# A change to a kernel

A Trainium2 kernel in Tile for eight cores. Each change is traced through the code before it is run; then its result is given, and at the end why.

## The inputs

From the reference program:

~~~python
D_MODEL = 1024
BATCH = 1
SEQ = 1024
DEPTH = 1
GRID_W = 64
CTX_LEN = 256
N_HEADS = 8
N_KV_HEADS = 2
HEAD_DIM = 128
Q_PER_KV = N_HEADS // N_KV_HEADS
ATTN_WIDTH = N_HEADS * HEAD_DIM
KV_WIDTH = N_KV_HEADS * HEAD_DIM
WINDOW = 128
BLOCK = 128
ROPE_THETA = 10000.0
D_RNN = D_MODEL
N_LRU_BLOCKS = 16
LRU_BLOCK = D_RNN // N_LRU_BLOCKS
LRU_C = 8.0
LRU_CONV_W = 4
LRU_CONV_LEFT = 2
N_DIRS = 2
D_FF = 3 * D_MODEL
FFN_CONV_W = 3
N_MOD = 6
EPS = 1e-6
NEG_INF = -1e30
IN_SPLITS = (D_RNN, D_RNN, ATTN_WIDTH, KV_WIDTH, KV_WIDTH, D_MODEL, D_MODEL)
D_IN = sum(IN_SPLITS)
kernel_name = 'hybrid_rglru_swa_convffn_prefix_dit'
_drawn_inputs = setup_float32
def setup_float32(seed: int = 0) -> dict:
    key = jax.random.key(0)
    ks = jax.random.split(key, 32)
    def nrm(k, shape, scale):
        return jax.random.normal(k, shape, jnp.float32) * scale
    u = jax.random.uniform(ks[14], (DEPTH, N_DIRS, D_RNN), jnp.float32, 0.9, 0.999)
    a0 = u ** (1.0 / LRU_C)
    return {
        'x': nrm(ks[0], (BATCH, SEQ, D_MODEL), 1.0),
        'c': nrm(ks[1], (BATCH, D_MODEL), 1.0),
        'ctx': nrm(ks[2], (BATCH, CTX_LEN, D_MODEL), 1.0),
        'c_ctx': nrm(ks[3], (D_MODEL,), 1.0),
        'w_mod': nrm(ks[4], (DEPTH, D_MODEL, N_MOD * D_MODEL), 0.5 * D_MODEL ** -0.5),
        'b_mod': nrm(ks[5], (DEPTH, N_MOD * D_MODEL), 0.02),
        'norm1_w': 1.0 + nrm(ks[6], (DEPTH, D_MODEL), 0.02),
        'w_in': nrm(ks[7], (DEPTH, D_MODEL, D_IN), D_MODEL ** -0.5),
        'lru_conv_w': nrm(ks[8], (DEPTH, LRU_CONV_W, D_RNN), LRU_CONV_W ** -0.5),
        'lru_conv_b': nrm(ks[9], (DEPTH, D_RNN), 0.02),
        'gate_a_w': nrm(ks[10], (DEPTH, N_DIRS, N_LRU_BLOCKS, LRU_BLOCK, LRU_BLOCK), LRU_BLOCK ** -0.5),
        'gate_a_b': nrm(ks[11], (DEPTH, N_DIRS, D_RNN), 0.02),
        'gate_x_w': nrm(ks[12], (DEPTH, N_DIRS, N_LRU_BLOCKS, LRU_BLOCK, LRU_BLOCK), LRU_BLOCK ** -0.5),
        'gate_x_b': nrm(ks[13], (DEPTH, N_DIRS, D_RNN), 0.02),
        'lru_lambda': jnp.log(a0) - jnp.log1p(-a0),
        'sink_logit': nrm(ks[15], (DEPTH, N_HEADS), 0.5),
        'w_o_rnn': nrm(ks[16], (DEPTH, D_RNN, D_MODEL), D_RNN ** -0.5),
        'w_o_attn': nrm(ks[17], (DEPTH, ATTN_WIDTH, D_MODEL), ATTN_WIDTH ** -0.5),
        'w_out': nrm(ks[18], (DEPTH, D_MODEL, D_MODEL), D_MODEL ** -0.5),
        'norm2_w': 1.0 + nrm(ks[19], (DEPTH, D_MODEL), 0.02),
        'w_up': nrm(ks[20], (DEPTH, D_MODEL, 2 * D_FF), D_MODEL ** -0.5),
        'ffn_conv_w': nrm(ks[21], (DEPTH, FFN_CONV_W, 2 * D_FF), FFN_CONV_W ** -0.5),
        'ffn_conv_b': nrm(ks[22], (DEPTH, 2 * D_FF), 0.02),
        'w_down': nrm(ks[23], (DEPTH, D_FF, D_MODEL), D_FF ** -0.5),
        'final_norm_w': 1.0 + nrm(ks[24], (D_MODEL,), 0.02),
    }
def setup_float32(seed=0):
    import zlib
    import numpy as np
    out = dict(_drawn_inputs(seed))
    spreads = {}
    factors = {'ctx': 2.918,
     'norm1_w': 6.571,
     'gate_a_b': 21.744,
     'gate_x_b': 8.0,
     'sink_logit': 8.0,
     'norm2_w': 8.0,
     'ffn_conv_b': 8.0,
     'final_norm_w': 8.028}
    for name, (base, spread) in spreads.items():
        noise = np.random.default_rng([zlib.crc32(name.encode()), seed]).standard_normal(out[name].shape)
        drawn = base * np.exp(spread * noise) if base else spread * noise
        out[name] = __import__('jax').numpy.asarray(drawn.astype(out[name].dtype))
    for name, factor in factors.items():
        out[name] = (out[name] * factor).astype(out[name].dtype)
    return out
def setup_inputs():
    return {k: jnp.asarray(v).astype(jnp.bfloat16) for k, v in setup_float32(0).items()}
~~~

## The kernel

This version passes the check below.

~~~python
import numpy as np
import concourse.bass as bass
from concourse import mybir
from concourse.libnrt import PhysicalAddress, get_dma_mask_from_physical, logical_to_physical_core_id
BF = mybir.dt.bfloat16
F32 = mybir.dt.float32
OP = mybir.AluOpType
AF = mybir.ActivationFunctionType
AX = mybir.AxisListType
CORES = ("core_a", "core_b", "hbm")
GROUPS = [list(range(8))]
NEG = -1e30
EPS = 1e-6
def input_shard_spec():
    return {
        "x": (None, CORES, None),
        "ctx": (None, CORES, None),
        "c": (None, CORES),
        "c_ctx": (CORES,),
        "w_mod": (None, CORES, None),
        "lru_conv_w": (None, None, CORES),
        "lru_conv_b": (None, CORES),
        "gate_a_w": (None, None, CORES, None, None),
        "gate_a_b": (None, None, CORES),
        "gate_x_w": (None, None, CORES, None, None),
        "gate_x_b": (None, None, CORES),
        "lru_lambda": (None, None, CORES),
        "sink_logit": (None, CORES),
    }
def _consts():
    ident = np.eye(128, dtype=np.float32)
    perm = np.zeros((128, 128), np.float32)
    for m in range(128):
        partner = m + 32 if (m // 32) % 2 == 0 else m - 32
        perm[partner, m] = 1.0
    i = np.arange(128)[:, None]
    j = np.arange(128)[None, :]
    mprev = np.where(j >= i, 0.0, NEG)
    mnext = np.where(j <= i, 0.0, NEG)
    inv = 10000.0 ** (-np.arange(0, 64, 2, dtype=np.float64) / 64.0)
    t = np.arange(1024)
    cos = np.zeros((128, 1024))
    sin = np.zeros((128, 1024))
    for p in range(128):
        pos = (t // 64) if p < 64 else (t % 64)
        ang = pos * inv[p % 32]
        cos[p] = np.cos(ang)
        sin[p] = np.sin(ang) * (1.0 if (p // 32) % 2 == 0 else -1.0)
    cs = np.zeros((2, 128, 64))
    for k, full in enumerate((cos, sin)):
        cs[k, 0:64, 0:16] = full[0:64, ::64]
        cs[k, 64:128] = full[64:128, 0:64]
    return np.concatenate([ident, perm, mprev, mnext, cs[0], cs[1], cos, sin], axis=1)
def _bc(ap, n):
    dims = [list(d) for d in ap.ap]
    return bass.AP(tensor=ap.tensor, offset=ap.offset, ap=[dims[0], [0, n]] + dims[1:])
def kernel(tc, ins, outs):
    nc = tc.nc
    from ml_dtypes import bfloat16
    cst_d = nc.inline_tensor(_consts().astype(bfloat16), name="cst")
    E = mybir.EngineType
    with (
        tc.sbuf_pool(name="base", bufs=1) as base,
        tc.psum_pool(name="ps", bufs=2) as ps,
        tc.manual_schedule(engines={E.PE, E.Activation, E.DVE, E.SP, E.Pool}),
    ):
        _body(tc, nc, ins, outs, cst_d, base, ps)
def _body(tc, nc, ins, outs, cst_d, base, ps):
    V, S, G, T = nc.vector, nc.scalar, nc.gpsimd, nc.tensor
    dma = nc.sync.dma_start
    sc_q = float(128 ** -0.5)
    SYNC = mybir.DependencyInfo(mybir.DependencyClass.Sync, mybir.DependencyReason.DATA)
    def after(d, inst):
        tc.add_manual_dep(d.ins, inst.ins.name, SYNC, reason="pace the load")
        return d
    def carve(ap):
        return ap.rearrange("p (a b) -> p a b", a=8)
    def mm(nm="mm"):
        return ps.tile([128, 512], F32, name=nm, tag="mm", bufs=4)
    def big(nm="S"):
        return ps.tile([128, 1024], F32, name=nm, tag="S", bufs=2)
    def send(cc, sem, d, s, **pat):
        inc = cc.remote_dma_broadcast_einops(d, s, remote_sem=cc.sems[sem], **pat)
        cc.wait_inc(cc.sems[sem], inc, acquire=[d])
    AG = dict(repeat="R p f -> S p R f")
    A2A = dict(rearrange="R p S f -> S p R f")
    cst = base.tile([128, 640], BF, name="cst_sb")
    rope = base.tile([128, 2, 1024], BF, name="rope")
    ident, perm = cst[:, 0:128], cst[:, 128:256]
    mprev, mnext = cst[:, 256:384], cst[:, 384:512]
    cosT, sinT = rope[:, 0], rope[:, 1]
    csO = base.tile([128, 2, 128], BF, name="csO")
    hxT = base.tile([128, 8, 1280], BF, name="hxT")
    xg_ = base.tile([128, 10240], BF, name="xg", tag="xg")
    xg = xg_[:, 0:8192].rearrange("p (j r f) -> p j r f", j=4, r=8)
    xgc = xg_[:, 8192:10240].rearrange("p (r f) -> p r f", r=8)
    xo = base.tile([128, 1024], BF, name="xo")
    xoT = base.tile([128, 8, 128], BF, name="xoT")
    w5 = base.tile([128, 5, 8, 128], BF, name="w5", tag="w5")
    wkv = base.tile([128, 8, 512], BF, name="wkv")
    wor = base.tile([128, 8, 1024], BF, name="wor", tag="wor")
    woa = base.tile([128, 8, 1024], BF, name="woa", tag="woa")
    wup = base.tile([128, 8, 2, 384], BF, name="wup")
    wmod2 = base.tile([128, 4096], BF, name="wmod2")
    fnA = base.tile([128, 512], BF, name="fnA")
    prA = base.tile([128, 56], F32, name="prA")
    prB = base.tile([128, 11], F32, name="prB")
    prC = base.tile([128, 32], F32, name="prC")
    mod1 = base.tile([128, 16, 2], F32, name="mod1")
    mod2 = base.tile([128, 32], F32, name="mod2")
    s1 = base.tile([128, 8, 2], F32, name="s1")
    s2 = base.tile([128, 8], F32, name="s2")
    g1h = base.tile([128, 8], F32, name="g1h")
    onesb = base.tile([128, 128], BF, name="onesb")
    onec = base.tile([128, 1], F32, name="onec")
    epsc = base.tile([128, 1], F32, name="epsc")
    dum = base.tile([128, 1], F32, name="dum")
    sinkb = base.tile([128, 1], BF, name="sinkb")
    c1 = base.tile([128, 2], F32, name="c1")
    nc1 = base.tile([128, 2], F32, name="nc1")
    gb_h = base.tile([128, 4], F32, name="gb_h")
    cdiag = base.tile([128, 4, 128], BF, name="cdiag")
    gw = base.tile([128, 4, 128], BF, name="gw")
    sh2b = base.tile([128, 8], BF, name="sh2b")
    prowB = base.tile([11, 128], BF, name="prowB")
    prowC = base.tile([32, 128], BF, name="prowC")
    p2s = base.tile([128, 32], F32, name="p2s")
    p2g = base.tile([128, 8, 32], F32, name="p2g")
    sil = base.tile([128, 2], BF, name="sil")
    negB = base.tile([128, 6], F32, name="negB")
    bup = base.tile([128, 6], F32, name="bup")
    early_cm = tc.sbuf_pool(name="early", bufs=1)
    early = early_cm.__enter__()
    cc2 = early.tile([128, 2], BF, name="cc2")
    wmod1 = early.tile([128, 2048], BF, name="wmod1")
    cx = early.tile([32, 1024], BF, name="cx")
    prowA = early.tile([56, 128], BF, name="prowA")
    w_in = ins["w_in"]
    dma(out=xo[:], in_=ins["x"][0])
    S.dma_start(out=cc2[:, 0:1], in_=ins["c"][:, :].rearrange("a b -> b a"))
    S.dma_start(out=cc2[:, 1:2], in_=ins["c_ctx"][:].unsqueeze(1))
    dma(out=cx[:], in_=ins["ctx"][0])
    dma(out=wmod1[:], in_=ins["w_mod"][0, :, 0:2048])
    dma(out=cst[:], in_=cst_d[:, 0:640])
    pid = nc.sync.partition_id()
    def load_w(slot, off):
        return dma(out=w5[:, slot], in_=w_in[0, :, bass.ds(off, 128)].rearrange("(k p) c -> p k c", p=128))
    load_w(0, pid * 128)
    dma(out=prowA[0:8, :], in_=ins["norm1_w"][0].rearrange("(k p) -> k p", p=128))
    dma(out=prowA[8:56, :], in_=ins["b_mod"][0].rearrange("(k p) -> k p", p=128))
    dma(out=prowB[0:4, :], in_=ins["lru_conv_w"][0])
    dma(out=prowB[4:5, :], in_=ins["lru_conv_b"][:, :])
    dma(out=prowB[5:7, :], in_=ins["gate_a_b"][0])
    dma(out=prowB[7:9, :], in_=ins["gate_x_b"][0])
    dma(out=prowB[9:11, :], in_=ins["lru_lambda"][0])
    V.memset(onec[:], 1.0)
    V.memset(epsc[:], EPS)
    V.memset(onesb[:], 1.0)
    G.memset(gw[:], 0.0)
    th = early.tile([128, 2], F32, name="th")
    junk = early.tile([128, 1024], BF, name="junk")
    junk2 = early.tile([32, 1024], BF, name="junk2")
    ssq = early.tile([128, 2], F32, name="ssq")
    rstd = early.tile([128, 2], F32, name="rstd")
    S.activation(dum[:], onec[:], AF.Exp)
    V.tensor_scalar(th[:], cc2[:], -80.0, None, OP.max)
    S.activation(th[:], th[:], AF.Exp, scale=-1.0)
    S.activation(dum[:], onec[:], AF.Sqrt)
    V.scalar_tensor_tensor(junk[:], xo[:], 1.0, xo[:], OP.mult, OP.mult, accum_out=ssq[:, 0:1])
    V.tensor_scalar(th[:], th[:], 1.0, None, OP.add)
    V.reciprocal(th[:], th[:])
    V.tensor_tensor(sil[:], th[:], cc2[:], OP.mult)
    S.activation(rstd[:, 0:1], ssq[:, 0:1], AF.Sqrt, scale=1.0 / 1024, bias=epsc[:])
    S.activation(junk2[:], cx[:], AF.Square, accum_out=ssq[0:32, 1:2])
    S.activation(rstd[0:32, 1:2], ssq[0:32, 1:2], AF.Sqrt, scale=1.0 / 1024, bias=epsc[0:32, :])
    pm1 = mm("pm1")
    for ct in range(16):
        T.matmul(pm1[:, 2 * ct:2 * ct + 2], wmod1[:, 128 * ct:128 * ct + 128], sil[:], start=True, stop=True)
    p1s = early.tile([128, 32], F32, name="p1s")
    p1g = early.tile([128, 8, 32], F32, name="p1g")
    dgx = early.tile([128, 128], BF, name="dgx")
    dgc = early.tile([32, 32], BF, name="dgc")
    V.reciprocal(rstd[:, 0:1], rstd[:, 0:1])
    V.tensor_scalar(dgx[:], ident, rstd[:, 0:1], None, OP.mult)
    V.tensor_copy(p1s[:], pm1[:, 0:32])
    front = tc.collective(replica_groups=GROUPS, shared_outs=[p1g[:], xg_[:]], sems=6)
    cc = front.__enter__()
    send(cc, 0, p1g[:], p1s[:], **AG)
    xs = early.tile([128, 8, 128], BF, name="xs")
    xsc = early.tile([128, 8, 32], BF, name="xsc")
    for j in range(4):
        p = mm("xt")
        for kk in range(2):
            k = 2 * j + kk
            T.matmul(p[:, 128 * kk:128 * kk + 128], xo[:, 128 * k:128 * k + 128], dgx[:], start=True, stop=True)
        dst = xs[:, 2 * j:2 * j + 2, :].rearrange("p k f -> p (k f)")
        if j % 2 == 0:
            V.tensor_copy(dst, p[:, 0:256])
        else:
            S.copy(dst, p[:, 0:256])
    V.reciprocal(rstd[0:32, 1:2], rstd[0:32, 1:2])
    V.tensor_scalar(dgc[:], ident[0:32, 0:32], rstd[0:32, 1:2], None, OP.mult)
    pxc = big("pxc")
    for k in range(8):
        T.matmul(pxc[:, 32 * k:32 * k + 32], cx[:, 128 * k:128 * k + 128], dgc[:], start=True, stop=True)
    S.copy(xsc[:].rearrange("p k f -> p (k f)"), pxc[:, 0:256])
    def send_x(j):
        send(cc, 1 + j, xg[:, j], xs[:, 2 * j:2 * j + 2, :].rearrange("p k f -> p (k f)"), **AG)
    send_x(0)
    send_x(1)
    send(cc, 5, xgc, xsc[:].rearrange("p k f -> p (k f)"), **AG)
    send_x(2)
    send_x(3)
    front.__exit__(None, None, None)
    def spread_table(k):
        small = cst[:, 512 + 64 * k:576 + 64 * k]
        lo, hi = small[0:64, 0:16], small[64:128, :]
        G.tensor_copy(rope[0:64, k, :].rearrange("p (a b) -> p a b", a=16),
                      bass.AP(tensor=lo.tensor, offset=lo.offset, ap=[list(lo.ap[0]), [1, 16], [0, 64]]))
        G.tensor_copy(rope[64:128, k, :].rearrange("p (a b) -> p a b", a=16),
                      bass.AP(tensor=hi.tensor, offset=hi.offset, ap=[list(hi.ap[0]), [0, 16], [1, 64]]))
    spread_table(0)
    spread_table(1)
    pt = mm("ptA")
    T.transpose(pt[:].bitcast(BF)[:, 0:56], prowA[:, :], ident[0:56, 0:56])
    V.tensor_copy(prA[:], pt[:].bitcast(BF)[:, 0:56])
    n1w, bmod, n2w = prA[:, 0:8], prA[:, 8:56], prC[:, 24:32]
    V.tensor_reduce(mod1[:].rearrange("p a b -> p (a b)"), p1g[:].rearrange("p r f -> p f r"), AX.X, OP.add)
    for j in range(2):
        V.tensor_tensor(mod1[:, :, j], mod1[:, :, j], bmod[:, 0:16], OP.add)
        es = V.scalar_tensor_tensor(s1[:, :, j], mod1[:, 8:16, j], 1.0, n1w, OP.add, OP.mult)
    after(load_w(2, pid * 128 + 1024), es)
    for h in range(2):
        dma(out=wkv[:, 4 * h:4 * h + 4, :],
            in_=w_in[0, 512 * h:512 * h + 512, 3072:3584].rearrange("(k p) c -> p k c", p=128))
    for g, nm in ((0, "gate_a_w"), (1, "gate_x_w")):
        for b in range(2):
            dma(out=gw[64 * b:64 * b + 64, g::2, 64 * b:64 * b + 64],
                in_=ins[nm][0, :, b].rearrange("d c e -> c d e"))
    load_w(1, pid * 128 + 2048)
    dma(out=csO[:], in_=cst_d[:, 640:2688].rearrange("p (a c) -> p a c", a=2)[:, :, bass.ds(pid * 128, 128)])
    load_w(3, pid * 128 + 3584)
    load_w(4, pid * 128 + 4608)
    for h in range(2):
        dma(out=wup[:, :, h, :],
            in_=ins["w_up"][0, :, bass.ds(pid * 384 + 3072 * h, 384)].rearrange("(k p) c -> p k c", p=128))
    for h in range(2):
        for w in range(3):
            fr = ins["ffn_conv_w"][0, w, bass.ds(pid * 384 + 3072 * h, 384)]
            o = 9 * h + 3 * w
            dma(out=prowC[o:o + 3, :], in_=fr.rearrange("(c p) -> c p", p=128))
        if h == 0:
            dma(out=prowC[24:32, :], in_=ins["norm2_w"][0].rearrange("(k p) -> k p", p=128))
        fb = ins["ffn_conv_b"][0, bass.ds(pid * 384 + 3072 * h, 384)]
        dma(out=prowC[18 + 3 * h:21 + 3 * h, :], in_=fb.rearrange("(c p) -> c p", p=128))
    dma(out=sinkb[:], in_=bass.AP(tensor=ins["sink_logit"], offset=0, ap=[[0, 128], [1, 1]]))
    px = mm("px")
    pxb = px[:].bitcast(BF)
    for k in range(8):
        T.transpose(pxb[:, 128 * k:128 * k + 128], xo[:, 128 * k:128 * k + 128], ident)
    S.copy(xoT[:].rearrange("p k q -> p (k q)"), pxb)
    ptB = mm("ptB")
    T.transpose(ptB[:].bitcast(BF)[:, 0:11], prowB[:, :], ident[0:11, 0:11])
    warm = mm("warm")
    for _ in range(2):
        T.matmul(warm[:], ident, cst[:, 0:512], start=True, stop=True)
    prx, prc = big("prx"), mm("prc")
    def mod_x(k):
        j, kk = k // 2, k % 2
        V.tensor_scalar(hxT[:, k, 0:1024].rearrange("p (r t) -> p r t", r=8), xg[:, j, :, 128 * kk:128 * kk + 128],
                        s1[:, k, 0:1], mod1[:, k, 0:1], OP.mult, OP.add)
        for c_ in range(2):
            T.matmul(prx[:, 512 * c_:512 * c_ + 512], w5[:, 0, k, :], hxT[:, k, 512 * c_:512 * c_ + 512],
                     start=(k == 0), stop=(k == 7))
    def mod_c(k, on_act=False):
        dst, src = hxT[:, k, 1024:1280].rearrange("p (r t) -> p r t", r=8), xgc[:, :, 32 * k:32 * k + 32]
        if on_act:
            S.activation(dst, src, AF.Identity, scale=s1[:, k, 1:2], bias=mod1[:, k, 1:2])
        else:
            V.tensor_scalar(dst, src, s1[:, k, 1:2], mod1[:, k, 1:2], OP.mult, OP.add)
        T.matmul(prc[:, 0:256], w5[:, 0, k, :], hxT[:, k, 1024:1280], start=(k == 0), stop=(k == 7))
    for k in range(4):
        mod_x(k)
    V.tensor_copy(prB[:], ptB[:].bitcast(BF)[:, 0:11])
    cvb = prB[:, 4:5]
    lam = prB[:, 9:11]
    t_a = early.tile([128, 2], F32, name="t_a")
    t_b = early.tile([128, 2], F32, name="t_b")
    V.tensor_scalar(t_a[:], lam, -1.0, None, OP.mult)
    V.tensor_tensor(t_b[:], t_a[:], lam, OP.max)
    S.activation(t_b[:], t_b[:], AF.Exp, scale=-1.0)
    S.activation(t_b[:], t_b[:], AF.Ln, bias=onec[:])
    S.activation(dum[:], onec[:], AF.Gelu_apprx_tanh)
    for d in range(2):
        V.tensor_scalar(gb_h[:, 2 * d:2 * d + 1], prB[:, 5 + d:6 + d], 0.5, None, OP.mult)
        V.tensor_scalar(gb_h[:, 2 * d + 1:2 * d + 2], prB[:, 7 + d:8 + d], 0.5, None, OP.mult)
    for k in range(4):
        G.tensor_scalar(cdiag[:, k, :], ident, prB[:, k:k + 1], None, OP.mult)
    for k in range(4):
        mod_c(k)
    for k in range(4, 6):
        mod_x(k)
    for k in range(4, 8):
        mod_c(k, k > 5)
    for k in range(6, 8):
        mod_x(k)
    hso = base.tile([128, 8, 160], BF, name="hso")
    for k in range(8):
        G.tensor_scalar(hso[:, k, 0:128], xs[:, k, :], s1[:, k, 0:1], mod1[:, k, 0:1], OP.mult, OP.add)
        G.tensor_scalar(hso[:, k, 128:160], xsc[:, k, :], s1[:, k, 1:2], mod1[:, k, 1:2], OP.mult, OP.add)
    V.scalar_tensor_tensor(t_a[:], t_a[:], 0.0, t_b[:], OP.max, OP.add)
    V.tensor_scalar(c1[:], t_a[:], 4.0, None, OP.mult)
    V.tensor_scalar(nc1[:], t_a[:], -4.0, None, OP.mult)
    early_cm.__exit__(None, None, None)
    mid_cm = tc.sbuf_pool(name="mid", bufs=1, reuse_waits="tile")
    mid = mid_cm.__enter__()
    rxp = mid.tile([128, 1286], BF, name="rxp", tag="rxp")
    for lo, hi in ((0, 2), (258, 261), (1285, 1286)):
        V.memset(rxp[:, lo:hi], 0.0)
    V.tensor_copy(rxp[:, 2:258], prc[:, 0:256])
    V.tensor_copy(rxp[:, 261:773], prx[:, 0:512])
    S.copy(rxp[:, 773:1285], prx[:, 512:1024])
    CH = ((0, 512), (512, 512), (1024, 256))
    xc = mid.tile([128, 1536], BF, name="xc")
    qc = mid.tile([128, 1024], BF, name="qc")
    gl = mid.tile([128, 1024], BF, name="gl")
    qss = []
    def q_chunk(c_):
        if not qss:
            qss.append(mid.tile([128, 1286], BF, name="qs", tag="rxp"))
        qs = qss[0]
        sl = slice(512 * c_, 512 * c_ + 512)
        p = mm("pq")
        for k in range(8):
            T.matmul(p[:], w5[:, 1, k, :], hxT[:, k, sl], start=(k == 0), stop=(k == 7))
        return p
    def q_trig(c_, p):
        qs = qss[0]
        sl = slice(512 * c_, 512 * c_ + 512)
        V.tensor_tensor(qc[:, sl], p[:], cosT[:, sl], OP.mult)
        V.tensor_tensor(qs[:, sl], p[:], sinT[:, sl], OP.mult)
    def rg_chunk(c_):
        sl = slice(512 * c_, 512 * c_ + 512)
        p = mm("rg")
        for k in range(8):
            T.matmul(p[:], w5[:, 2, k, :], hxT[:, k, sl], start=(k == 0), stop=(k == 7))
        S.activation(gl[:, sl], p[:], AF.Gelu_apprx_tanh)
    def conv1d(lo, n):
        o = 0 if lo == 1024 else 259 + lo
        p = mm("cv")
        for k in range(4):
            T.matmul(p[:, 0:n], cdiag[:, k, :], rxp[:, o + k:o + k + n], start=(k == 0), stop=(k == 3))
        if lo == 1024:
            S.activation(xc[:, 0:256], p[:, 0:256], AF.Identity, bias=cvb)
            V.tensor_copy(xc[:, 1280:1536], xc[:, 0:256])
        else:
            V.tensor_scalar(xc[:, 256 + lo:256 + lo + n], p[:, 0:n], cvb, None, OP.add)
    rr = [None, None]
    ii = [None, None]
    aa = [None, None]
    tt = [None, None]
    ss = [None, None]
    def gate(d, g):
        xo_ = 256 * d
        if g == 0:
            rr[d] = dst = mid.tile([128, 1280], F32, name=f"r{d}", tag=f"r{d}")
        else:
            ii[d] = dst = mid.tile([128, 1280], BF, name=f"i{d}")
        pa, pb = big("gS"), mm("gm")
        for c_ in range(2):
            T.matmul(pa[:, 512 * c_:512 * c_ + 512], gw[:, 2 * d + g, :], xc[:, xo_ + 512 * c_:xo_ + 512 * c_ + 512],
                     start=True, stop=True)
        T.matmul(pb[:, 0:256], gw[:, 2 * d + g, :], xc[:, xo_ + 1024:xo_ + 1280], start=True, stop=True)
        bias = gb_h[:, 2 * d + g:2 * d + g + 1]
        S.activation(dst[:, 0:1024], pa[:], AF.Tanh, scale=0.5, bias=bias)
        S.activation(dst[:, 1024:1280], pb[:, 0:256], AF.Tanh, scale=0.5, bias=bias)
    def decay(d):
        aa[d] = mid.tile([128, 1280], F32, name=f"a{d}")
        tt[d] = mid.tile([128, 1280], BF, name=f"t{d}")
        S.activation(aa[d][:], rr[d][:], AF.Exp, scale=nc1[:, d:d + 1], bias=nc1[:, d:d + 1])
        S.activation(tt[d][:], rr[d][:], AF.Tanh, scale=c1[:, d:d + 1], bias=c1[:, d:d + 1])
    def inject_sq(d):
        ss[d] = mid.tile([128, 1280], BF, name=f"s{d}")
        (V, G)[d].tensor_tensor(ss[d][:], aa[d][:], aa[d][:], OP.mult)
    def inject(d):
        V.tensor_scalar(ss[d][:], ss[d][:], 1.0, None, OP.add)
        return V.tensor_tensor(ss[d][:], ss[d][:], tt[d][:], OP.mult)
    xis = [None, None]
    def gated_mult(d):
        xis[d] = mid.tile([128, 1280], BF, name=f"xi{d}", tag="xi")
        G.tensor_tensor(xis[d][:], ii[d][:], xc[:, 256 * d:256 * d + 1280], OP.mult)
    def gated_add(d):
        G.tensor_tensor(ii[d][:], xis[d][:], xc[:, 256 * d:256 * d + 1280], OP.add)
    def load_sq(w, nm, h):
        return dma(out=w[:, 4 * h:4 * h + 4, :],
                   in_=ins[nm][0, 512 * h:512 * h + 512, :].rearrange("(k p) c -> p k c", p=128))
    rg_chunk(0)
    conv1d(*CH[2])
    conv1d(*CH[0])
    conv1d(*CH[1])
    gate(0, 0)
    gate(0, 1)
    gated_mult(0)
    gated_add(0)
    rg_chunk(1)
    gate(1, 0)
    gate(1, 1)
    S.activation(dum[:], onec[:], AF.Exp)
    pkk, pvv = mm("pkk"), mm("pvv")
    for hd in range(2):
        for k in range(8):
            T.matmul(pkk[:, 160 * hd:160 * hd + 160], wkv[:, k, 128 * hd:128 * hd + 128], hso[:, k, :],
                     start=(k == 0), stop=(k == 7))
    for k in range(8):
        T.matmul(pvv[:, 0:256], hso[:, k, 0:128], wkv[:, k, 256:512], start=(k == 0), stop=(k == 7))
    for hd in range(2):
        for k in range(8):
            T.matmul(pvv[:, 256 + 32 * hd:288 + 32 * hd], wkv[:, k, 256 + 128 * hd:384 + 128 * hd], hso[:, k, 128:160],
                     start=(k == 0), stop=(k == 7))
    kvt = mid.tile([128, 2, 320], BF, name="kvt")
    kc_ = mid.tile([128, 2, 2, 128], BF, name="kc_")
    V.tensor_copy(kvt[:, :, 0:160], pkk[:, 0:320].rearrange("p (h f) -> p h f", h=2))
    for hd in range(2):
        for a_ in range(2):
            V.tensor_tensor(kc_[:, a_, hd, :], kvt[:, hd, 0:128], csO[:, a_, :], OP.mult)
    pk = mm("pk")
    for hd in range(2):
        T.matmul(pk[:, 128 * hd:128 * hd + 128], ident, kc_[:, 0, hd, :], start=True, stop=False)
        T.matmul(pk[:, 128 * hd:128 * hd + 128], perm, kc_[:, 1, hd, :], start=False, stop=True)
    V.tensor_copy(kvt[:, :, 160:288], pvv[:, 0:256].rearrange("p (h f) -> p h f", h=2))
    V.tensor_copy(kvt[:, :, 288:320], pvv[:, 256:320].rearrange("p (h f) -> p h f", h=2))
    V.tensor_copy(kvt[:, :, 0:128], pk[:, 0:256].rearrange("p (a b) -> p a b", a=2))
    kvs = mid.tile([128, 8, 320], BF, name="kvs", tag="kvs")
    for hd in range(2):
        ekv = V.tensor_copy(kvs[:, 4 * hd:4 * hd + 4, :], _bc(kvt[:, hd, :], 4))
    kvr = mid.tile([128, 8, 320], BF, name="kvr")
    land = base.tile([128, 8, 512], BF, name="land", tag="wkv")
    land = land[:].rearrange("p a b -> p (a b)")
    gabT = land[:, 0:2048].rearrange("p (s g f) -> p s g f", s=8, g=2)
    yrT = carve(land[:, 2048:3072])
    yaT = carve(land[:, 3072:4096])
    middle = tc.collective(replica_groups=GROUPS, shared_outs=[kvr[:], p2g[:], land], sems=5)
    cc = middle.__enter__()
    send(cc, 0, kvr[:], kvs[:], **A2A)
    after(dma(out=wmod2[:], in_=ins["w_mod"][0, :, 2048:6144]), ekv)
    load_sq(wor, "w_o_rnn", 0)
    qT = mid.tile([128, 1024], BF, name="qT")
    vct = mid.tile([128, 8, 32], BF, name="vct")
    decay(0)
    gated_mult(1)
    inject_sq(0)
    q_trig(0, q_chunk(0))
    inject(0)
    decay(1)
    pq1 = q_chunk(1)
    inject_sq(1)
    gated_add(1)
    V.tensor_copy(vct[:], kvr[:, :, 288:320])
    load_sq(wor, "w_o_rnn", 1)
    vv = mid.tile([128, 2, 128], BF, name="vv")
    def q_rope(c_):
        sl = slice(512 * c_, 512 * c_ + 512)
        p = mm("qr")
        T.matmul(p[:], ident, qc[:, sl], start=True, stop=False)
        T.matmul(p[:], perm, qss[0][:, sl], start=False, stop=True)
        S.activation(qT[:, sl], p[:], AF.Copy, scale=sc_q)
    def v_tokens():
        pv = mm("pv")
        pvb = pv[:].bitcast(BF)
        for t in range(2):
            T.transpose(pvb[:, 128 * t:128 * t + 128], vct[:, 4 * t:4 * t + 4, :].rearrange("p a b -> p (a b)"), ident)
        S.copy(vv[:].rearrange("p a b -> p (a b)"), pvb[:, 0:256])
    load_sq(woa, "w_o_attn", 0)
    wout_ = base.tile([128, 10240], BF, name="wout", tag="xg")
    wout = wout_[:, 0:8192].rearrange("p (k c) -> p k c", k=8)
    gg = [None, None]
    hs = []
    ww = []
    def weigh(d, eng):
        gg[d] = mid.tile([128, 1280], BF, name=f"g{d}", tag=f"s{d}")
        eng.tensor_tensor(gg[d][:], ii[d][:], ww[d][:], OP.mult)
    def scan(d, half):
        g_ = gg[d]
        if half == 0:
            hs.append(mid.tile([128, 1280], BF, name=f"h{d}", tag=f"i{d}"))
        h = hs[d]
        sl = slice(640 * half, 640 * half + 640) if d == 0 else slice(1279 - 640 * half, 639 if half == 0 else None, -1)
        init = 0.0 if half == 0 else (h[:, 639:640] if d == 0 else h[:, 640:641])
        V.tensor_tensor_scan(h[:, sl], aa[d][:, sl], g_[:, sl], init, OP.mult, OP.add)
    def rnn_out():
        yr = mid.tile([128, 1024], BF, name="yr")
        G.tensor_tensor(yr[:], hs[0][:, 256:1280], hs[1][:, 0:1024], OP.add)
        ey_ = G.tensor_tensor(yr[:], yr[:], gl[:], OP.mult)
        send(cc, 2, yrT, yr[:].rearrange("p (s f) -> p s f", s=8), **A2A)
        return ey_
    ya = mid.tile([128, 8, 320], BF, name="ya", tag="kvs")[:].rearrange("p a b -> p (a b)")
    gab = mid.tile([128, 1280], F32, name="gab", tag="r0")[:].bitcast(BF)[:, 0:2048].rearrange("p (s g f) -> p s g f", s=8, g=2)
    st_ = {}
    def blocks(b):
        return [x for x in (b - 1, b, b + 1) if 0 <= x < 8]
    def scores(b):
        blks = blocks(b)
        nl = 128 * len(blks)
        lo = 512 - nl
        sp = big("sp")
        q = qT[:, 128 * b:128 * b + 128]
        masks = ([(lo, mprev)] if b > 0 else []) + ([(384, mnext)] if b < 7 else [])
        T.matmul(sp[:, lo:512], q, kvr[:, blks[0]:blks[-1] + 1, 0:128], start=True, stop=False)
        for mi, (mo, mk) in enumerate(masks):
            T.matmul(sp[:, mo:mo + 128], ident, mk, start=False, stop=(mi == len(masks) - 1))
        T.matmul(sp[:, 512:768], q, kvr[:, :, 128:160], start=True, stop=True)
        T.matmul(sp[:, 768:769], onesb[0:1, :], sinkb[0:1, :], start=True, stop=True)
        nm = mid.tile([128, 1], F32, name="nm", bufs=3)
        den = mid.tile([128, 1], F32, name="den", bufs=3)
        P = mid.tile([128, 642], BF, name="P", bufs=3)
        n = 769 - lo
        V.tensor_reduce(nm[:], sp[:, lo:769], AX.X, OP.max, negate=True)
        S.activation(P[:, 0:n], sp[:, lo:769], AF.Exp, bias=nm[:], accum_out=den[:])
        st_[b] = [P, den, n - 1, None]
    def normalise(b):
        P, den, n, _ = st_[b]
        V.reciprocal(den[:], den[:])
        V.tensor_scalar(P[:, 0:n], P[:, 0:n], den[:], None, OP.mult)
    def transposes(b):
        P, den, n, _ = st_[b]
        pt_ = mm("pT")
        pt = pt_[:].bitcast(BF)
        for x in range(n // 128):
            T.transpose(pt[:, 128 * x:128 * x + 128], P[:, 128 * x:128 * x + 128], ident)
        PT = mid.tile([128, 640], BF, name="PT", bufs=2)
        if b in (0, 1, 3, 5, 7):
            V.tensor_copy(PT[:, 0:n], pt[:, 0:n])
        else:
            S.copy(PT[:, 0:n], pt[:, 0:n])
        st_[b][3] = PT
    def output(b, cols=()):
        P, den, n, PT = st_.pop(b)
        po = mm("po")
        tiles = blocks(b) + [8, 9]
        for x, tl in enumerate(tiles):
            T.matmul(po[:, 0:128], kvr[:, tl, 160:288] if tl < 8 else vv[:, tl - 8, :], PT[:, 128 * x:128 * x + 128], start=(x == 0), stop=(x == len(tiles) - 1))
        for j, col in enumerate(cols):
            h, c_ = col // 3, col % 3
            for k in range(8):
                T.matmul(po[:, 128 + j:129 + j], wup[:, k, h, 128 * c_:128 * c_ + 128], sh2b[:, k:k + 1], start=(k == 0), stop=(k == 7))
            S.activation(negB[:, col:col + 1], po[:, 128 + j:129 + j], AF.Copy, scale=-1.0)
        return S.copy(ya[:, 128 * b:128 * b + 128], po[:, 0:128])
    gps = {}
    def gate_mm(i, ks=range(8)):
        gi, c_ = i // 2, i % 2
        if 0 in ks:
            gps[i] = mm("ga")
        p = gps[i]
        for k in ks:
            T.matmul(p[:], w5[:, 3 + gi, k, :], hxT[:, k, 512 * c_:512 * c_ + 512], start=(k == 0), stop=(k == 7))
    def gate_act(i):
        gi, c_ = i // 2, i % 2
        S.activation(gab[:, 4 * c_:4 * c_ + 4, gi, :], gps[i][:].rearrange("p (s f) -> p s f", s=4), AF.Tanh, scale=0.5)
    def merge_part(p, w, src, gq, c_, o=None):
        ct = 4 * gq + c_
        o = 128 * c_ if o is None else o
        for k in range(8):
            T.matmul(p[:, o:o + 128], w[:, k, 128 * ct:128 * ct + 128], src[:, k, :], start=(k == 0), stop=(k == 7))
    sh2, g2 = mod2[:, 8:16], mod2[:, 24:32]
    def conv_params():
        pc = mm("pc")
        pcb = pc[:].bitcast(BF)
        T.transpose(pcb[:, 0:32], prowC[:, :], ident[0:32, 0:32])
        V.tensor_copy(prC[:], pcb[:, 0:32])
    def up_shift():
        taps = prC[:, 0:18].rearrange("p (h w c) -> p h w c", h=2, w=3)
        bq = bup[:].rearrange("p (h c) -> p h c", h=2)
        G.tensor_tensor(bq, taps[:, :, 0, :], taps[:, :, 1, :], OP.add)
        G.tensor_tensor(bq, bq, taps[:, :, 2, :], OP.add)
        G.tensor_tensor(bup[:], bup[:], negB[:], OP.mult)
        G.tensor_tensor(bup[:], prC[:, 18:24], bup[:], OP.subtract)
    def root(d):
        w_ = mid.tile([128, 1280], BF, name=f"w{d}", tag=f"t{d}")
        S.activation(w_[:], ss[d][:], AF.Sqrt, scale=0.25)
        ww.append(w_)
    def mod_partial():
        pm2 = mm("pm2")
        for ct in range(32):
            T.matmul(pm2[:, ct:ct + 1], wmod2[:, 128 * ct:128 * ct + 128], sil[:, 0:1], start=True, stop=True)
        ep = V.tensor_copy(p2s[:], pm2[:, 0:32])
        send(cc, 1, p2g[:], p2s[:], **AG)
        after(load_sq(woa, "w_o_attn", 1), ep)
        for h in range(2):
            load_sq(wout, "w_out", h)
    def mod_total():
        G.tensor_tensor(p2g[:, 0:4, :], p2g[:, 0:4, :], p2g[:, 4:8, :], OP.add)
        G.tensor_tensor(p2g[:, 0:2, :], p2g[:, 0:2, :], p2g[:, 2:4, :], OP.add)
        G.tensor_tensor(mod2[:], p2g[:, 0, :], p2g[:, 1, :], OP.add)
        G.tensor_tensor(mod2[:], mod2[:], bmod[:, 16:48], OP.add)
        G.tensor_copy(sh2b[:], sh2)
        G.tensor_scalar(g1h[:], mod2[:, 0:8], 0.5, None, OP.mult)
        G.tensor_scalar(s2[:], mod2[:, 16:24], 1.0, None, OP.add)
        G.tensor_tensor(s2[:], s2[:], n2w, OP.mult)
    gate_mm(0)
    q_rope(0)
    scores(0)
    scores(1)
    q_trig(1, pq1)
    v_tokens()
    gate_mm(1)
    conv_params()
    gate_act(0)
    S.activation(dum[:], onec[:], AF.Sqrt)
    normalise(0)
    normalise(1)
    transposes(0)
    inject(1)
    output(0)
    root(0)
    transposes(1)
    root(1)
    S.activation(dum[:], onec[:], AF.Exp)
    output(1)
    scores(2)
    weigh(0, V)
    mod_partial()
    scores(3)
    gate_act(1)
    scan(0, 0)
    q_rope(1)
    normalise(2)
    transposes(2)
    gate_mm(2)
    mod_total()
    scan(0, 1)
    scores(4)
    output(2, (0,))
    normalise(3)
    weigh(1, V)
    transposes(3)
    gate_act(2)
    scores(5)
    gate_mm(3, range(4))
    scan(1, 0)
    output(3, (1,))
    normalise(4)
    transposes(4)
    scores(6)
    gate_mm(3, range(4, 8))
    scan(1, 1)
    ey = rnn_out()
    output(4, (2,))
    normalise(5)
    scores(7)
    transposes(5)
    gate_act(3)
    send(cc, 3, gabT.rearrange("p s g f -> p s (g f)"), gab.rearrange("p s g f -> p s (g f)"), **A2A)
    output(5, (3,))
    normalise(6)
    transposes(6)
    output(6, (4, 5))
    normalise(7)
    transposes(7)
    ey = output(7)
    send(cc, 4, yaT, carve(ya[:, 0:1024]), **A2A)
    up_shift()
    pRs = [mm("mg"), mm("mg")]
    for gq in range(2):
        for c_ in range(4):
            merge_part(pRs[gq], wor, yrT, gq, c_)
    middle.__exit__(None, None, None)
    w_down = ins["w_down"][0].rearrange("(r c p) d -> c p r d", r=8, c=3)
    wd = [base.tile([128, 8, 1024], BF, name="wd0", tag="wor")]
    def load_wd(c, h):
        return dma(out=wd[c][:, 4 * h:4 * h + 4, :], in_=w_down[c][:, 4 * h:4 * h + 4, :])
    after(load_wd(0, 0), ey)
    m12 = mid.tile([128, 1280], F32, name="m12", tag="r1")[:].bitcast(BF)
    m1 = m12[:, 0:1024].rearrange("p (a b) -> p a b", a=8)
    m2 = m12[:, 1024:2048].rearrange("p (a b) -> p a b", a=8)
    def merge_gate(dst, gi, p, o, c0, n):
        sl = slice(c0, c0 + n)
        return V.scalar_tensor_tensor(dst[:, sl, :], gabT[:, sl, gi, :], 1.0,
                                      p[:, o:o + 128 * n].rearrange("p (s f) -> p s f", s=n), OP.add, OP.mult)
    for gq in range(2):
        merge_gate(m1, 0, pRs[gq], 0, 4 * gq, 4)
    for c0, n in ((0, 4), (4, 2), (6, 2)):
        p = mm("mg")
        for c_ in range(n):
            merge_part(p, woa, yaT, 0, c0 + c_, o=128 * c_)
        em = merge_gate(m2, 1, p, 0, c0, n)
        V.tensor_tensor(m1[:, c0:c0 + n, :], m1[:, c0:c0 + n, :], m2[:, c0:c0 + n, :], OP.add)
    fn_src = bass.AP(tensor=ins["final_norm_w"], offset=0, ap=[[512, 2], [0, 64], [1, 512]])
    after(dma(out=fnA[:], in_=fn_src), em)
    x2T = base.tile([128, 8, 128], F32, name="x2T")
    x2q = carve(mid.tile([128, 1280], BF, name="x2q", tag="t1")[:, 0:1024])
    S.activation(dum[:], onec[:], AF.Sqrt)
    psq = big("psq")
    h2 = carve(mid.tile([128, 1280], BF, name="h2", tag="t0")[:, 0:1024])
    h2g_ = base.tile([128, 8, 1280], BF, name="h2g", tag="hxT")
    h2g = h2g_[:].rearrange("p k t -> p (k t)")[:, 0:8192].rearrange("p (k t) -> p k t", k=8)
    rs2 = mid.tile([128, 128], F32, name="rs2")
    rsg = base.tile([128, 4096], BF, name="rsg", tag="wmod2")[:, 0:2048].bitcast(F32)
    def square_sum(ct):
        T.matmul(psq[:, 0:128], onesb[:], x2q[:, ct, :], start=(ct == 0), stop=(ct == 7))
    with tc.collective(replica_groups=GROUPS, shared_outs=[h2g, rsg], sems=5) as cc:
        pws = [mm("wo") for _ in range(2)]
        def wo_mm(ct, ks):
            for k in ks:
                T.matmul(pws[ct][:, 0:128], wout[:, k, 128 * ct:128 * ct + 128], m1[:, k, :], start=(k == 0), stop=(k == 7))
        wo_mm(0, range(6))
        wo_mm(1, range(6))
        for ct in range(8):
            if ct > 1:
                pws.append(mm("wo"))
                wo_mm(ct, range(8))
            else:
                wo_mm(ct, (6, 7))
            p = pws[ct]
            V.scalar_tensor_tensor(x2T[:, ct, :], p[:, 0:128], g1h[:, ct:ct + 1], xoT[:, ct, :], OP.mult, OP.add)
            S.activation(h2[:, ct, :], x2T[:, ct, :], AF.Copy, scale=s2[:, ct:ct + 1])
            V.tensor_tensor(x2q[:, ct, :], x2T[:, ct, :], x2T[:, ct, :], OP.mult)
            if ct > 1:
                square_sum(ct - 2)
            if ct % 2 == 1:
                j = ct // 2
                send(cc, j, h2g[:, 2 * j:2 * j + 2, :].rearrange("p k (r t) -> p k r t", r=8), h2[:, 2 * j:2 * j + 2, :],
                     repeat="R p k t -> S p k R t")
        square_sum(6)
        square_sum(7)
        S.activation(rs2[:], psq[:, 0:128], AF.Sqrt, scale=1.0 / 1024, bias=epsc[:])
        erec = V.reciprocal(rs2[:], rs2[:])
        send(cc, 4, carve(rsg), rs2[:], **AG)
    S.activation(dum[:], onec[:], AF.Gelu_apprx_tanh)
    mid_cm.__exit__(None, None, None)
    late_cm = tc.sbuf_pool(name="late", bufs=1, reuse_waits="tile")
    late = late_cm.__enter__()
    hh = late.tile([128, 3, 1024], BF, name="hh")
    wd.append(base.tile([128, 8, 1024], BF, name="wd1", tag="woa"))
    wd.append(base.tile([128, 10240], BF, name="wd2", tag="xg")[:, 0:8192].rearrange("p (k c) -> p k c", k=8))
    hhT = base.tile([128, 5, 8, 128], BF, name="hhT", tag="w5")
    og_t = late.tile([128, 8192], BF, name="og")
    og = og_t[:]
    tail = tc.collective(replica_groups=GROUPS, shared_outs=[hhT[:], og_t[:]], sems=5)
    cc = tail.__enter__()
    def exchange(c):
        send(cc, c, hhT[:, c], hh[:, c, :].rearrange("p (s t) -> p s t", s=8), **A2A)
    def up(unit, chunks, ks):
        c_, h = unit
        for k in ks:
            for tk in range(2):
                T.matmul(chunks[tk], wup[:, k, h, 128 * c_:128 * c_ + 128], h2g[:, k, 512 * tk:512 * tk + 512],
                         start=(k == 0), stop=(k == 7))
    def taps_of(unit):
        c_, h = unit
        w = [prC[:, 9 * h + 3 * i + c_:9 * h + 3 * i + c_ + 1] for i in range(3)]
        return w, bup[:, 3 * h + c_:3 * h + c_ + 1], negB[:, 3 * h + c_:3 * h + c_ + 1]
    def scaled(unit):
        t_ = late.tile([128, 1026], F32, name="t_", bufs=3)
        nb_ = taps_of(unit)[2]
        V.tensor_copy(t_[:, 0:1026:1025], bass.AP(tensor=nb_.tensor, offset=nb_.offset, ap=[list(nb_.ap[0]), [0, 2]]))
        return t_
    tts = {}
    def rescale(n_, part_):
        if n_ not in tts:
            tts[n_] = scaled(seq[n_])
            us[n_] = late.tile([128, 1024], F32, name="u", bufs=4)
        t_, u = tts[n_], us[n_]
        w, bc, _ = taps_of(seq[n_])
        lo, n, p = part_
        e = V.tensor_tensor(t_[:, lo + 1:lo + n + 1], p, rsg[:, lo:lo + n], OP.mult)
        S.activation(u[:, lo:lo + n], t_[:, lo + 1:lo + n + 1], AF.Identity, scale=w[1], bias=bc)
        return e
    us = {}
    def tap(n_, i, lo, hi):
        t_, u = tts[n_], us[n_]
        w = taps_of(seq[n_])[0]
        V.scalar_tensor_tensor(u[:, lo:hi], t_[:, lo + i:hi + i], w[i], u[:, lo:hi], OP.mult, OP.add)
    def side_tap(n_):
        t_, u = tts[n_], us[n_]
        w = taps_of(seq[n_])[0]
        u2 = late.tile([128, 1024], F32, name="u2", bufs=2)
        S.activation(u2[:], t_[:, 2:1026], AF.Copy, scale=w[2])
        G.tensor_tensor(u[:], u[:], u2[:], OP.add)
    gas = {}
    def gelu(n_, lo=0, hi=1024):
        if lo == 0:
            gas[n_] = late.tile([128, 1024], BF, name="ga", bufs=2)
        S.activation(gas[n_][:, lo:hi], us[n_][:, lo:hi], AF.Gelu_apprx_tanh)
    def wide_unit():
        p = big("pu")
        return [p[:, 0:512], p[:, 512:1024]], [(0, 1024, p[:])]
    def split_unit():
        pa, pb = mm("pua"), mm("pub")
        return [pa[:], pb[:]], [(0, 512, pa[:]), (512, 512, pb[:])]
    def up_half(n_, tk):
        c_, h = seq[n_]
        for k in range(8):
            T.matmul(units[n_][0][tk], wup[:, k, h, 128 * c_:128 * c_ + 128], h2g[:, k, 512 * tk:512 * tk + 512],
                     start=(k == 0), stop=(k == 7))
    seq = [(0, 0), (0, 1), (1, 0), (1, 1), (2, 0), (2, 1)]
    units = [wide_unit(), wide_unit()]
    for j in range(4):
        for n_ in range(2):
            up(seq[n_], units[n_][0], (2 * j, 2 * j + 1))
    for c, h in ((0, 1), (1, 0), (1, 1), (2, 0), (2, 1)):
        after(load_wd(c, h), erec)
    for n_ in range(2, 6):
        units.append(split_unit())
    for n_ in (2, 3):
        for tk in range(2):
            up_half(n_, tk)
    rescale(0, units[0][1][0])
    rescale(1, units[1][1][0])
    tap(0, 0, 0, 1024)
    side_tap(0)
    for v in units[2][1]:
        rescale(2, v)
    tap(1, 0, 0, 1024)
    side_tap(1)
    gelu(0)
    tap(2, 0, 0, 1024)
    side_tap(2)
    up_half(4, 0)
    G.tensor_tensor(hh[:, 0, :], gas[0][:], us[1][:], OP.mult)
    exchange(0)
    for v in units[3][1]:
        rescale(3, v)
    tap(3, 0, 0, 1024)
    side_tap(3)
    up_half(5, 0)
    up_half(4, 1)
    up_half(5, 1)
    MID = 511
    rescale(4, units[4][1][0])
    rescale(5, units[5][1][0])
    gelu(2)
    G.tensor_tensor(hh[:, 1, :], gas[2][:], us[3][:], OP.mult)
    exchange(1)
    tap(4, 0, 0, 512)
    tap(4, 2, 0, MID)
    gelu(4, 0, MID)
    tap(5, 0, 0, 512)
    rescale(4, units[4][1][1])
    tap(5, 2, 0, MID)
    G.tensor_tensor(hh[:, 2, 0:MID], gas[4][:, 0:MID], us[5][:, 0:MID], OP.mult)
    tap(4, 0, 512, 1024)
    rescale(5, units[5][1][1])
    tap(4, 2, MID, 1024)
    gelu(4, MID, 1024)
    tap(5, 0, 512, 1024)
    tap(5, 2, MID, 1024)
    V.tensor_tensor(hh[:, 2, MID:1024], gas[4][:, MID:1024], us[5][:, MID:1024], OP.mult)
    exchange(2)
    S.activation(dum[:], onec[:], AF.Sqrt)
    PIECES = ((0, 64), (64, 64))
    acc0 = big("acc0")
    acc = [[(0, 4, acc0[:, 0:512]), (4, 4, acc0[:, 512:1024])],
           [(0, 4, mm("acc1a")), (4, 2, mm("acc1b")), (6, 2, big("acc1c"))]]
    def piece(t, off, n):
        return t[:, 64 * off:64 * (off + n)].rearrange("p (s f) -> p s f", s=8)
    def down(c, pi, dts=range(8)):
        off, n = PIECES[pi]
        for d0, nd, a_ in acc[pi]:
            for dt in range(d0, d0 + nd):
                if dt not in dts:
                    continue
                o = n * (dt - d0)
                for r in range(8):
                    T.matmul(a_[:, o:o + n], wd[c][:, r, 128 * dt:128 * dt + 128], hhT[:, c, r, off:off + n],
                             start=(c == 0 and r == 0 and dt == d0), stop=(c == 2 and r == 7 and dt == d0 + nd - 1))
    x3s, sqs, pms, fss, ots = {}, {}, {}, {}, {}
    def residual(pi, grp):
        off, n = PIECES[pi]
        if grp == 0:
            x3s[pi] = late.tile([128, 8, n], BF, name=f"x3_{off}")
            sqs[pi] = late.tile([128, 8, 128 // n, n], BF, name=f"sq_{off}")
        x3, sq = x3s[pi], sqs[pi]
        d0, nd, a_ = acc[pi][grp]
        ds_ = slice(d0, d0 + nd)
        y3_ = late.tile([128, 4, n], F32, name="y3", bufs=2)
        y3 = y3_[:, 0:nd]
        g2c = g2[:, ds_]
        V.tensor_tensor(y3, a_[:, 0:nd * n].rearrange("p (d t) -> p d t", d=nd),
                        bass.AP(tensor=g2c.tensor, offset=g2c.offset, ap=[list(g2c.ap[0]), [1, nd], [0, n]]), OP.mult)
        V.tensor_tensor(x3[:, ds_, :], y3, x2T[:, ds_, off:off + n], OP.add)
        xd = x3[:, ds_, :]
        S.activation(sq[:, ds_], bass.AP(tensor=xd.tensor, offset=xd.offset,
                                         ap=[list(xd.ap[0]), [n, nd], [0, 128 // n], [1, n]]), AF.Square)
    def stats(pi):
        off, n = PIECES[pi]
        x3, sq = x3s[pi], sqs[pi]
        nq = 128 // n
        pt_ = mm("po3")
        pt = pt_[:].bitcast(BF)
        dq = 8 // nq
        for d in range(8):
            g, j = d // dq, d % dq
            T.transpose(pt[g * n:(g + 1) * n, 128 * j:128 * j + 128], x3[:, d, :], ident)
        pms[pi] = pm = late.tile([128, 8 * n], F32, name="pm")
        V.tensor_tensor(pm[:], pt[:, 0:8 * n], fnA[:], OP.mult)
        pf = mm("pf")
        for d in range(8):
            T.matmul(pf[:, 0:1], sq[:, d].rearrange("p a b -> p (a b)"), onesb[:, 0:1], start=(d == 0), stop=(d == 7))
        fss[pi] = fs = late.tile([128, 1], F32, name=f"fs_{off}")
        S.activation(fs[:], pf[:, 0:1], AF.Sqrt, scale=1.0 / 1024, bias=epsc[:])
    def deliver(cc, pi):
        off, n = PIECES[pi]
        w = 8 * n
        fs = fss[pi]
        ots[pi] = ot = late.tile([128, w], BF, name=f"ot_{off}")
        V.reciprocal(fs[:], fs[:])
        V.tensor_scalar(ot[:], pms[pi][:], fs[:], None, OP.mult)
        og_ = piece(og, off, n)
        for arm in tc.SwitchCoreId([mybir.EngineType.Pool]):
            me = arm.logical % 8
            root = arm.logical - me
            dst = PhysicalAddress.from_phys(logical_to_physical_core_id(root, arm.node_id_4), node_id=arm.node_id_4)
            mask = get_dma_mask_from_physical(arm.pa.phys, dst.phys)
            if me != 0:
                cc.remote_dma(og_[:, me, :], ot[:], remote_sem=cc.sems[3 + pi], pid=dst.pnc, routing_id=dst.rid,
                              dma_engine_mask=mask)
            if me == 0:
                count = 0
                for r in range(1, 8):
                    src = PhysicalAddress.from_phys(logical_to_physical_core_id(root + r, arm.node_id_4),
                                                    node_id=arm.node_id_4)
                    count += bin(get_dma_mask_from_physical(src.phys, dst.phys)).count("1")
                cc.wait_inc(cc.sems[3 + pi], count, acquire=[og_])
    down(0, 0)
    down(0, 1)
    down(1, 0)
    down(2, 0)
    residual(0, 0)
    residual(0, 1)
    down(1, 1)
    stats(0)
    deliver(cc, 0)
    for grp, (d0, nd, _) in enumerate(acc[1]):
        down(2, 1, range(d0, d0 + nd))
        residual(1, grp)
    stats(1)
    deliver(cc, 1)
    tail.__exit__(None, None, None)
    with tc.If(pid == 0):
        o4 = outs[0][0].rearrange("(r q) d -> q r d", q=128)
        def store(pi, own):
            off, n = PIECES[pi]
            w = 8 * n
            for g in range(128 // n):
                dst = o4[off:off + n, :, w * g:w * g + w]
                if own:
                    dma(out=dst[:, 0, :], in_=ots[pi][n * g:n * g + n, :])
                else:
                    dma(out=dst[:, 1:8, :], in_=piece(og, off, n)[n * g:n * g + n, 1:8, :])
        store(0, True)
        store(0, False)
        store(1, True)
        store(1, False)
    late_cm.__exit__(None, None, None)
~~~

## The check

Each version is built for the chip and then run in the instruction-level simulator with its race detector on. The run must end, and the outputs must be finite and agree with the reference within bounds. A version can fail by a data race, a semaphore race, a deadlock, NaN or inf, wrong values, a read of memory that it has not written, or a refusal by the build. The simulator fills memory that was never written with NaN and refuses most reads of bytes that still belong to an earlier tile. Tile gives a tile its slot at its first write; tiles of one tag take their slots in the order in which the code first writes them, while other ready work may be reordered; a deadlock over slots is found when the kernel is built.

## Change 1, to the kernel above

~~~diff
--- before.py
+++ after.py
@@ -374,10 +374,11 @@
         bias = gb_h[:, 2 * d + g:2 * d + g + 1]
         S.activation(dst[:, 0:1024], pa[:], AF.Tanh, scale=0.5, bias=bias)
         S.activation(dst[:, 1024:1280], pb[:, 0:256], AF.Tanh, scale=0.5, bias=bias)
-    def decay(d):
+    def decay_a(d):
         aa[d] = mid.tile([128, 1280], F32, name=f"a{d}")
+        S.activation(aa[d][:], rr[d][:], AF.Exp, scale=nc1[:, d:d + 1], bias=nc1[:, d:d + 1])
+    def decay_t(d):
         tt[d] = mid.tile([128, 1280], BF, name=f"t{d}")
-        S.activation(aa[d][:], rr[d][:], AF.Exp, scale=nc1[:, d:d + 1], bias=nc1[:, d:d + 1])
         S.activation(tt[d][:], rr[d][:], AF.Tanh, scale=c1[:, d:d + 1], bias=c1[:, d:d + 1])
     def inject_sq(d):
         ss[d] = mid.tile([128, 1280], BF, name=f"s{d}")
@@ -446,16 +447,15 @@
     load_sq(wor, "w_o_rnn", 0)
     qT = mid.tile([128, 1024], BF, name="qT")
     vct = mid.tile([128, 8, 32], BF, name="vct")
-    decay(0)
+    decay_a(0)
+    decay_t(0)
     gated_mult(1)
+    q_trig(0, q_chunk(0))
     inject_sq(0)
-    q_trig(0, q_chunk(0))
-    inject(0)
-    decay(1)
+    decay_a(1)
     pq1 = q_chunk(1)
     inject_sq(1)
     gated_add(1)
-    V.tensor_copy(vct[:], kvr[:, :, 288:320])
     load_sq(wor, "w_o_rnn", 1)
     vv = mid.tile([128, 2, 128], BF, name="vv")
     def q_rope(c_):
@@ -469,7 +469,7 @@
         pvb = pv[:].bitcast(BF)
         for t in range(2):
             T.transpose(pvb[:, 128 * t:128 * t + 128], vct[:, 4 * t:4 * t + 4, :].rearrange("p a b -> p (a b)"), ident)
-        S.copy(vv[:].rearrange("p a b -> p (a b)"), pvb[:, 0:256])
+        V.tensor_copy(vv[:].rearrange("p a b -> p (a b)"), pvb[:, 0:256])
     load_sq(woa, "w_o_attn", 0)
     wout_ = base.tile([128, 10240], BF, name="wout", tag="xg")
     wout = wout_[:, 0:8192].rearrange("p (k c) -> p k c", k=8)
@@ -596,67 +596,74 @@
         G.tensor_scalar(g1h[:], mod2[:, 0:8], 0.5, None, OP.mult)
         G.tensor_scalar(s2[:], mod2[:, 16:24], 1.0, None, OP.add)
         G.tensor_tensor(s2[:], s2[:], n2w, OP.mult)
-    gate_mm(0)
     q_rope(0)
+    gate_mm(0, range(4))
+    V.tensor_copy(vct[:], kvr[:, :, 288:320])
     scores(0)
+    gate_mm(0, range(4, 8))
     scores(1)
+    v_tokens()
+    inject(0)
+    gate_mm(1, range(4))
+    normalise(0)
+    scores(2)
+    transposes(0)
+    decay_t(1)
     q_trig(1, pq1)
-    v_tokens()
-    gate_mm(1)
-    conv_params()
+    normalise(1)
     gate_act(0)
+    output(0)
+    transposes(1)
+    gate_mm(1, range(4, 8))
+    q_rope(1)
+    normalise(2)
     S.activation(dum[:], onec[:], AF.Sqrt)
-    normalise(0)
-    normalise(1)
-    transposes(0)
+    root(0)
     inject(1)
-    output(0)
-    root(0)
-    transposes(1)
+    output(1)
+    gate_mm(2, range(4))
+    transposes(2)
     root(1)
     S.activation(dum[:], onec[:], AF.Exp)
-    output(1)
-    scores(2)
+    gate_mm(2, range(4, 8))
+    output(2)
+    scores(3)
     weigh(0, V)
+    gate_act(1)
     mod_partial()
-    scores(3)
-    gate_act(1)
+    scores(4)
+    gate_act(2)
+    normalise(3)
+    transposes(3)
+    gate_mm(3, range(2))
     scan(0, 0)
-    q_rope(1)
-    normalise(2)
-    transposes(2)
-    gate_mm(2)
     mod_total()
-    scan(0, 1)
-    scores(4)
-    output(2, (0,))
-    normalise(3)
-    weigh(1, V)
-    transposes(3)
-    gate_act(2)
+    output(3)
     scores(5)
-    gate_mm(3, range(4))
-    scan(1, 0)
-    output(3, (1,))
     normalise(4)
     transposes(4)
+    gate_mm(3, range(2, 5))
+    scan(0, 1)
+    output(4, (0,))
     scores(6)
-    gate_mm(3, range(4, 8))
+    normalise(5)
+    weigh(1, V)
+    transposes(5)
+    gate_mm(3, range(5, 8))
+    gate_act(3)
+    scan(1, 0)
+    output(5, (1, 2))
+    scores(7)
+    normalise(6)
+    transposes(6)
+    output(6, (3, 4))
+    normalise(7)
+    transposes(7)
     scan(1, 1)
     ey = rnn_out()
-    output(4, (2,))
-    normalise(5)
-    scores(7)
-    transposes(5)
-    gate_act(3)
     send(cc, 3, gabT.rearrange("p s g f -> p s (g f)"), gab.rearrange("p s g f -> p s (g f)"), **A2A)
-    output(5, (3,))
-    normalise(6)
-    transposes(6)
-    output(6, (4, 5))
-    normalise(7)
-    transposes(7)
-    ey = output(7)
+    conv_params()
+    ey = output(7, (5,))
     send(cc, 4, yaT, carve(ya[:, 0:1024]), **A2A)
     up_shift()
     pRs = [mm("mg"), mm("mg")]
~~~

### Trace

1. The diff, hunk by hunk.
 - `decay` is split into `decay_a` (tile `aa[d]`, Exp from `rr[d]`) and `decay_t` (tile `tt[d]`, Tanh from `rr[d]`).
 - Middle section: `q_trig(0, ...)` moves before `inject_sq(0)`. `inject(0)` and the Tanh half of `decay(1)` move later. The copy of `vct` from `kvr` moves later.
 - `v_tokens`: the PSUM read of `pv` into `vv` moves from ACT to DVE.
 - Attention schedule: `gate_mm`, `scores`, `normalise`, `transposes`, `output`, `inject`, `root`, `weigh`, `scan`, `q_trig(1)` and `q_rope(1)` are reordered, touching tags `mm` (4 slots), `S` (2), `P` (3), `PT` (2), and `s0/s1`, `t0/t1`, `i0/i1`, `r0`. The `cols` arguments of `output` move by one block. `conv_params()` moves from before `gate_act(0)` to just before `output(7, (5,))`.

2. Split of `decay`. `aa[1]` is still written in `decay_a(1)` before `inject_sq(1)` reads it on Pool. `tt[0]` is written in `decay_t(0)` before `inject(0)`, and `tt[1]` in `decay_t(1)`, before `inject(1)`. `rr[0]` is last read in `decay_t(0)`, so `gab` (tag `r0`), first written by `gate_act(0)`, finds the slot free. `rr[1]` (tag `r1`) is next used by `m12`, far later. This closes.

3. `vct` and `v_tokens`. The copy `V.tensor_copy(vct[:], kvr[:, :, 288:320])` is traced before `v_tokens()`, so the transposes read written bytes. The DVE copy takes one PSUM input and writes bf16 to SBUF; the Trainium skill's PSUM page allows VectorE reads of any dtype at element-aligned addresses. `vv` is first read in `output(0)`, after that copy. Legal and ordered.

4. Do the `mm` slots run out and stop PE?
 - Before `q_rope(0)`, `pq1` is live. `qr` is freed by its ACT copy. `ga0` makes two long-lived tiles; `pv` is freed by DVE, after the reductions of scores 0 and 1, whose matmuls precede it.
 - `gate_mm(1, range(4))` makes `{pq1, ga0, ga1}`, three. `transposes(0)` takes the fourth once `pv` is free; its DVE copy needs nothing later on PE.
 - Then `q_trig(1, pq1)` frees `pq1`, and `gate_act(0)` frees `ga0`, whose k = 4..7 were issued earlier. `output(0)` therefore finds a slot.
 - `q_rope(1)` has `{ga1, qr}` plus transients. `gate_mm(2, range(4))` gives `{ga1, ga2}`; `transposes(2)` and `output(2)` use the other two slots, freed by ACT copies in order.
 - `gate_act(1)` precedes `mod_partial`, and `gate_act(2)` comes before `gate_mm(3, range(2))`. From then one long-lived tile, `ga3`, remains until `gate_act(3)`, after `gate_mm(3, range(5, 8))`.
 At no point are four tiles held by later PE work, provided slots come from a free pool. A strict ring would already stop the passing code: its `transposes(1)` would wait on `ga1`, whose `gate_act(1)` follows `output(1)`. No cycle here.

5. Tags `S`, `P`, `PT`. `scores(2)` needs the bank pair of `sp(0)`, freed by the Exp of block 0 on ACT. `P` holds blocks 0, 1, 2 at most when `scores(2)` runs; `scores(3)` comes after `output(2)`, and `scores(5)` after `output(3)`, with block 4 outstanding. At the end `scores(7)` follows `output(5)` with block 6 outstanding. `PT` never holds more than two: `transposes(1)` comes after `output(0)`, and `transposes(2)` after `output(1)`. These fit.

6. Do queries arrive in time? `scores(0)` to `scores(3)` use `qT` columns 0 to 511 from `q_rope(0)`. `scores(4)` starts at column 512, and `q_rope(1)` is traced before it, after `q_trig(1, pq1)` has filled `qc` and `qs`. Ordered.

7. The recurrence. `root(0)` follows `inject(0)`; `w0` takes tag `t0` after the last read of `tt[0]`. `root(1)` follows `inject(1)`. `ww` is appended 0 then 1. `weigh(0, V)` reads `ww[0]` after `root(0)`; `scan(0, 0)`, `scan(0, 1)`, `weigh(1, V)`, `scan(1, 0)`, `scan(1, 1)` keep halves in order, and `rnn_out` follows the last. Correct.

8. `conv_params()` moved. What it writes: `V.tensor_copy(prC[:], pcb[:, 0:32])`. `prC` is `base.tile([128, 32], F32, name="prC")`, and the printed code has no other write to it; the DMAs fill `prowC`, a different tile. Who reads `prC`?
 - `up_shift()` reads taps and `prC[:, 18:24]`; it still comes after `conv_params()`.
 - `taps_of` in the tail is later still.
 - `n1w, bmod, n2w = prA[:, 0:8], prA[:, 8:56], prC[:, 24:32]`: `n2w` is a view of `prC`.
 The view is only named there; its use is in `mod_total`: `G.tensor_tensor(s2[:], s2[:], n2w, OP.mult)`.

9. Is `mod_total()` traced before or after the new place of `conv_params()`? The new order is `gate_mm(3, range(2))`, `scan(0, 0)`, `mod_total()`, `output(3)`, `scores(5)`, ... `scan(1, 1)`, `ey = rnn_out()`, `send(cc, 3, ...)`, `conv_params()`. So Pool's multiply by `n2w` is traced ahead of the sole write of `prC`. Before the change, `conv_params()` stood ahead of `gate_act(0)`, so the write preceded the read.

10. Could dependency tracking save it? Tile orders accesses by the traced sequence: a read traced first gains no read-after-write edge to a later write; at most the later write waits for the read. The multiply precedes that write in the dependency order. `prC` has not even received its slot by a first write. Columns 24 to 31 hold nothing that the kernel has written, on every schedule and every core.

11. Remaining use of `mod_total`: `sh2b` is made before `output(4, (0,))`, the first block with `cols`, and columns 0, 1, 2, 3, 4, 5 of `negB` are all covered by blocks 4, 5, 6 and 7. `up_shift` follows `output(7, (5,))`. Only `s2` is hurt; it would scale `h2` and carry NaN onward if the read were let through.

12. Weighing. The slot tags, query order, recurrence and V path close by the lines quoted. One fault stands, certain on every schedule: `n2w` is read in `mod_total()` before `conv_params()` first writes `prC`. The check names a read of unwritten memory as a failure by itself, met at that read before NaN can travel through `s2` to an output. The forecast is a failure by a read of never-written memory.

Verdict before the run: it reads memory that it has not written, or goes out of bounds (chance of passing: 3 in 100).

### Result

The version read memory that it had not written, or went out of bounds.

~~~text
concourse.bass_interp.WorkerFailure: Worker process crashed during simulation: 1 (exit code 1), 3 (exit code 1), 4 (exit code 1), 5 (exit code 1), 8 (exit code 1)
Worker 1 raised RuntimeError: Attempt to read data for sbuf tensor prC_118 (id: 22) accessed memory that's uninitialized
(The other workers' errors are in this exception's `raised`, and on stderr.)
~~~

## Trying a fix

Steps 8 to 10 found this fault: the uninitialized sbuf tensor prC_118 (id: 22) in worker 1's message is `prC`, read through `n2w` in `mod_total()`. A repair can put `conv_params()` ahead of that call; directly before it keeps the rest of the new order.

~~~diff
--- before.py
+++ after.py
@@ -638,4 +638,5 @@
     gate_mm(3, range(2))
     scan(0, 0)
+    conv_params()
     mod_total()
     output(3)
@@ -663,5 +664,4 @@
     ey = rnn_out()
     send(cc, 3, gabT.rearrange("p s g f -> p s (g f)"), gab.rearrange("p s g f -> p s (g f)"), **A2A)
-    conv_params()
     ey = output(7, (5,))
     send(cc, 4, yaT, carve(ya[:, 0:1024]), **A2A)
~~~

The sole write of `prC` now precedes the Pool multiply that reads `n2w`, and also `up_shift()` and the tail. The added risk is the slot of `pc` under tag `mm`: only `ga3` is held there for long, and the DVE copy frees `pc` without later PE work. A second fault could still show beyond `mod_total()`, where the failed run told nothing, but the traced tags and sends close, so passing is likely. Chance of passing: 90 in 100.

The patched version passed the check.

The run confirms that the read of `n2w` finds written bytes, and no further fault showed; the patched version was not run on a chip. The patch cures the fault and gives up only the late place of `conv_params()`. Its copy into `prC` now stands behind `scan(0, 0)` on DVE, and the last multiply of `mod_total()` waits for it.

## Why change 1 failed

The rule is Tile's: dependencies follow the traced order, so a read traced before the tile's only write has nothing to wait for. Before the change, `conv_params()` was called ahead of `gate_act(0)`, and so ahead of `mod_total()`.

A chip would be harmed (not run): by the code, `s2` would take leftover bytes instead of `norm2_w`, nothing recomputes it, and it scales `h2`.

The trace in hindsight. The forecast was right, and by the true cause: steps 8 to 10 decide it.

Step 1 is false where it says the `cols` arguments "move by one block". Column 0 goes from block 2 to 4, column 1 from 3 to 5, column 2 from 4 to 5, column 3 from 5 to 6 and column 5 from 6 to 7; column 4 stays at block 6. Nothing rested on it, since step 11 lists the new blocks correctly.

Step 4 left its slot argument conditional on a free pool. The patched version keeps that order, with the `mm` tile of `conv_params()` moved between `scan(0, 0)` and `mod_total()`, and it passed, so no deadlock follows under the check.

To carry over. When a reordering moves a helper that holds a tile's only write, follow every named view of that tile (here `n2w` of `prC`) to its uses inside other helpers, and check that the write is still called before each of them.
